# A change to a kernel

A Trainium2 kernel in Tile. Each change is traced through the code before it is run; then its result is given, and at the end why.

## The inputs

From the reference program:

~~~python
D_MODEL = 1024
BATCH = 1
SEQ = 256
DEPTH = 2
N_A = DEPTH // 2
N_B = DEPTH - N_A
N_DENSE = (DEPTH + 1) // 2
N_MOE = DEPTH // 2
CONV_WIDTH = 3
HEAD_DIM = 64
N_HEADS = D_MODEL // (2 * HEAD_DIM)
V_DIM = 2 * HEAD_DIM
D_FF = 256 * ((8 * D_MODEL // 3 + 255) // 256)
N_EXPERTS = 8
TOP_K = 2
D_FF_EXPERT = 7 * D_MODEL // 2
Q_BLOCK = 128
EPS = 1e-6
kernel_name = "yoco_shortconv_diffattn_moe"
_drawn_inputs = setup_inputs
def setup_inputs(seed: int = 0) -> dict:
    key = jax.random.key(seed)
    ks = jax.random.split(key, 24)
    D = D_MODEL
    f32 = jnp.float32
    def nrm(k, shape, scale):
        return jax.random.normal(k, shape, f32) * scale
    def gain(k, shape):
        return 1.0 + 0.02 * jax.random.normal(k, shape, f32)
    kv_width = 2 * N_HEADS * HEAD_DIM + N_HEADS * V_DIM
    return {
        "x": jax.random.normal(ks[0], (BATCH, SEQ, D), f32),
        "ln_mix": gain(ks[1], (DEPTH, D)),
        "ln_ffn": gain(ks[2], (DEPTH, D)),
        "conv_w_in": nrm(ks[3], (N_A, D, 3 * D), D ** -0.5),
        "conv_w": nrm(ks[4], (N_A, CONV_WIDTH, D), CONV_WIDTH ** -0.5),
        "conv_w_out": nrm(ks[5], (N_A, D, D), D ** -0.5),
        "ln_kv": gain(ks[6], (D,)),
        "w_kv": nrm(ks[7], (D, kv_width), D ** -0.5),
        "k_norm": gain(ks[8], (HEAD_DIM,)),
        "attn_w_q": nrm(ks[9], (N_B, D, 2 * N_HEADS * HEAD_DIM), D ** -0.5),
        "q_norm": gain(ks[10], (N_B, HEAD_DIM)),
        "lam_params": nrm(ks[11], (N_B, 4, HEAD_DIM), 0.1),
        "sub_norm": gain(ks[12], (N_B, V_DIM)),
        "attn_w_o": nrm(ks[13], (N_B, N_HEADS * V_DIM, D), (N_HEADS * V_DIM) ** -0.5),
        "ffn_w_gu": nrm(ks[14], (N_DENSE, D, 2 * D_FF), D ** -0.5),
        "ffn_w_down": nrm(ks[15], (N_DENSE, D_FF, D), D_FF ** -0.5),
        "router_w": nrm(ks[16], (N_MOE, D, N_EXPERTS), D ** -0.5),
        "moe_w_gu": nrm(ks[17], (N_MOE, N_EXPERTS, D, 2 * D_FF_EXPERT), D ** -0.5),
        "moe_w_down": nrm(ks[18], (N_MOE, N_EXPERTS, D_FF_EXPERT, D), D_FF_EXPERT ** -0.5),
    }
def setup_inputs(seed=0):
    import zlib
    import numpy as np
    out = dict(_drawn_inputs(seed))
    spreads = {}
    factors = {'ln_kv': 2.851, 'k_norm': 4.676, 'q_norm': 2.86, 'sub_norm': 3.72}
    for name, (base, spread) in spreads.items():
        noise = np.random.default_rng([zlib.crc32(name.encode()), seed]).standard_normal(out[name].shape)
        drawn = base * np.exp(spread * noise) if base else spread * noise
        out[name] = __import__('jax').numpy.asarray(drawn.astype(out[name].dtype))
    for name, factor in factors.items():
        out[name] = (out[name] * factor).astype(out[name].dtype)
    return out
~~~

## The kernel

This version passes the check below. Parts that the changes do not touch are left out, as marked.

~~~python
import math
from contextlib import ExitStack
from functools import partial
import concourse.bass as bass
import concourse.tile as tile
from concourse import mybir
from concourse._compat import with_exitstack
from concourse.masks import make_identity
F32 = mybir.dt.float32
F32R = mybir.dt.float32r
I32 = mybir.dt.int32
AF = mybir.ActivationFunctionType
ALU = mybir.AluOpType
AX = mybir.AxisListType
PSUM = bass.MemoryType.PSUM
P = 128
EPS = 1e-6
# ... lines 18 to 26 stand in the diff
    68, 40, 53.02, 52, 70, 56, 63.01, 56.01, 64, 66.02, 72.01, 71, 75.02, 75.04, 75.05, 75.06, 76, 81.02, 86, 90.01,
    89, 98, 72, 81.01, 92.01, 100, 76.01, 83, 82.01, 93, 92, 98.01, 96.01, 103, 103.01, 105.01, 105, 118, 10, 10.01,
    11, 17.01, 17, 19, 20, 21, 27.02, 31, 27.03, 31.02, 31.01, 33, 37, 37.01, 41.01, 41.02, 48, 48.02, 48.01, 48.03,
    53, 53.01, 61, 63, 63.02, 63.03, 64.01, 66.01, 66, 67, 75, 75.01, 78, 79, 79.01, 81, 82, 83.01, 89.01, 90, 94,
    94.01, 94.02, 94.03, 95, 96, 105.02, 111, 111.01, 111.03, 111.02, 111.04, 114, 114.01]
ROUTE = [
# ... lines 33 to 40 stand in the diff
          ffn_w_down, router_w, moe_w_gu, moe_w_down, out):
    nc = tc.nc
    D = x.shape[2]
    KD = D // P
    NT = x.shape[1] // P
# ... lines 46 to 51 stand in the diff
    small = ctx.enter_context(tc.tile_pool(name="small", bufs=4))
    psum = ctx.enter_context(tc.tile_pool(name="psum", bufs=4, space=PSUM))
    split = ctx.enter_context(tc.tile_pool(name="split", bufs=SPLIT))
    rawp = ctx.enter_context(tc.tile_pool(name="raw", bufs=RAW))
    hTp = ctx.enter_context(tc.tile_pool(name="hT", bufs=3))
    pairs = ctx.enter_context(tc.tile_pool(name="pairs", bufs=PAIRS))
    rooms = ctx.enter_context(tc.tile_pool(name="rooms", bufs=ROOMS))
    n_ = [0]
    def nm(s):
        n_[0] += 1
        return f"{s}_{n_[0]}"
    def room(*dims, dt=F32, pool=rooms):
        t = pool.tile([P, 2048], F32, tag="raw", name=nm("room"))
        t = t.bitcast(dt) if dt is not F32 else t
        names = "abc"[:len(dims)]
        spec = f"p ({' '.join(names)}) -> p {' '.join(names)}"
        return t[:, :math.prod(dims)].rearrange(spec, **dict(zip(names, dims)))
    def bank(tag="B"):
        return psum.tile([P, 512], F32, tag=tag, name=nm("ps" + tag))
    def bank3(tag="B"):
        return bank(tag).rearrange("p (a b) -> p a b", b=P)
    def col_src(w, c0, n):
        return w.rearrange("(k p) n -> p k n", p=P)[:, :, c0:c0 + n]
    def row_src(w, r0, n):
        return w[r0:r0 + n].rearrange("(k p) n -> p k n", p=P)
    def load(src, pieces=1, pool=None):
        if not isinstance(src, tuple):
            m = src.shape[1] // 2
            src = (src[:, :m], src[:, m:])
        got = []
        for part in src:
            a, b = part.shape[1:]
            v = room(a, b, pool=pool() if pool else rawp)
            s = a // pieces
            for i in range(pieces):
                nc.sync.dma_start(v[:, i * s:(i + 1) * s], part[:, i * s:(i + 1) * s])
            got += [v[:, i] for i in range(a)]
        return got
    def in_split():
        return [split.tile([P, 1024], F32R, tag=i, name=nm(i)) for i in ("hi", "lo")]
    def in_room():
        r = room(2, 1024, dt=F32R, pool=pairs)
        return r[:, 0], r[:, 1]
    places = [[in_room] * 4, [in_split] * 4]
    def quarter(v, g, place):
        n, b = len(v), v[0].shape[1]
        hi, lo = place()
        got = [tuple(i[:, j * b:(j + 1) * b] for i in (hi, lo)) for j in range(n)]
        whole = bass.AP(tensor=v[0].tensor, offset=v[0].offset, ap=[v[0].ap[0], [1, n * b]])
        def to_hi(j=None):
            if j is None and g is None:
                nc.scalar.activation(hi[:, :n * b], whole, AF.Copy)
            else:
                for j in range(n) if j is None else [j]:
                    nc.scalar.activation(got[j][0], v[j], AF.Copy, scale=1.0 if g is None else g[:, j:j + 1])
        def to_lo(j=None, by=nc.vector):
            if j is None and g is None:
                nc.vector.tensor_sub(lo[:, :n * b], whole, hi[:, :n * b].bitcast(F32))
# ... lines 110 to 117 left out
    def quarters(v, g=None):
        places.append(places.pop(0))
        per = max(1, 1024 // v[0].shape[1])
        return [quarter(v[i:i + per], None if g is None else g[:, i:i + per], place)
                for i, place in zip(range(0, len(v), per), places[0])]
    def halves(v, g=None, fine=False, pool=()):
        got = []
        for q, hi, lo in quarters(v, g):
            for j in range(len(q)) if fine else [None]:
                hi(j)
                lo(j, nc.gpsimd if len(got) + (j or 0) in pool else nc.vector)
            got += q
        return got
    def mm3(ps, xh, xl, wh, wl, first, last):
        nc.tensor.matmul(ps, xh, wh, start=first, stop=False)
        nc.tensor.matmul(ps, xl, wh, start=False, stop=False)
        nc.tensor.matmul(ps, xh, wl, start=False, stop=last)
    def run_at(at, i):
        for p, f in at:
            if p == i:
                f()
    def cols(ps, xT, w, outer="k", at=()):
        n = len(w)
        w0 = w[0][0].shape[1]
        ts_ = range(len(ps))
        order = [(t, k) for k in range(n) for t in ts_] if outer == "k" else [(t, k) for t in ts_ for k in range(n)]
        for i, (t, k) in enumerate(order):
            run_at(at, i)
            xh, xl = xT(t)
            mm3(ps[t][:, :w0], xh[:, k], xl[:, k], *w[k], k == 0, k == n - 1)
    def rows(acc, aT, w, first, last, outer="all", f0=0, at=(), cuts=CUTS):
        n = len(w)
        ts_, hs_ = range(len(acc)), range(len(cuts))
        if outer == "all":
            seq = [(t, h, k) for k in range(n) for t in ts_ for h in hs_]
        else:
            hs = [(h, k) for h in hs_ for k in range(n)]
            ks = [(h, k) for k in range(n) for h in hs_]
            seq = [(t, h, k) for t in ts_ for h, k in (ks if outer[t] == "k" else hs)]
        for i, (t, h, k) in enumerate(seq):
            run_at(at, i)
            c, m = cuts[h]
            s = slice(c, c + m)
            wh, wl = (i[:, s] for i in w[k])
            mm3(acc[t][h][:, :m], aT[t][0][:, f0 + k], aT[t][1][:, f0 + k], wh, wl,
                first and k == 0, last and k == n - 1)
    xs = [const.tile([P, D], F32, tag=f"x{t}", name=f"x{t}") for t in range(NT)]
# ... lines 165 to 179 left out
    for i, src in ((0, k_norm), (1, q_norm[0])):
# ... lines 181 to 185 left out
    ident = const.tile([P, P], F32, tag="ident", name="ident")
# ... lines 187 to 189 left out
    def turned(rows_, name):
        n = rows_.shape[0]
        got = const.tile([P, n], F32, tag=name, name=name)
# ... lines 193 to 197 left out
    for _ in range(WARM):
# ... lines 199 to 206 left out
        nc.vector.tensor_reduce(ls, lpm, axis=AX.X, op=ALU.add)
# ... lines 208 to 212 left out
    def rstd_of(ss, n, scale, pre=None):
        r = small.tile([P, 16], F32, tag="rstd", name=nm("rstd"), bufs=6)[:, :n]
# ... lines 215 to 217 left out
        nc.gpsimd.tensor_scalar(r, ss, scale, EPS, op0=ALU.mult, op1=ALU.add)
# ... lines 219 to 222 left out
    def evac(hi, lo, ps):
        nc.scalar.activation(hi, ps, AF.Copy)
        nc.vector.tensor_sub(lo, ps, hi.bitcast(F32))
    def evac_by(hi, lo, ps, g):
        nc.scalar.activation(hi, ps, AF.Copy, scale=g)
        nc.vector.scalar_tensor_tensor(lo, ps, g, hi.bitcast(F32), op0=ALU.mult, op1=ALU.subtract)
# ... lines 229 to 232 left out
    def new_T():
        return tuple(hTp.tile([P, KD, P], F32R, tag="hT" + i, name=nm("hT" + i)) for i in "hl")
    def untransposed(t):
        return t.rearrange("p k n -> p (k n)")
# ... lines 237 to 241 left out
    class Norm:
        def __init__(self):
            self.hT, self.r = {}, {}
        def half(self, t, b, acc=None):
# ... lines 246 to 256 left out
        def turn(self, t, b, acc=None):
            def run():
                with tc.high_priority():
                    self.half(t, b, acc)
            return run
# ... lines 262 to 266 left out
    N = Norm()
# ... lines 268 to 272 left out
    nc.sync.dma_start(lp, bass.AP(tensor=lam_params.tensor, offset=lam_params.offset, ap=[[0, P], [64, 4], [1, 64]]))
# ... lines 274 to 277 left out
    def in_tile(c0, at=(), v=None):
        ps = [bank("A") for _ in range(NT)]
# ... lines 280 to 303 left out
        got = [bc_[:, i, t] for t in range(NT)]
# ... lines 305 to 307 left out
    at = [(CONV[0], N.turn(1, 0)), (CONV[1], N.turn(1, 1)), (CONV[2], N.rms(0)), (CONV[3], N.rms(1))]
# ... lines 309 to 322 left out
        at = [(3, conv(h, 0, u)), (6, conv(h, 1, u))]
    late_consts()
    acc = accs()
    rows(acc, zT, halves(load(row_src(conv_w_out[0], 0, 512))), True, False, "hh", 0,
         at=[(2, conv(1, 0, u)), (4, conv(1, 1, u))])
    N = Norm()
    rows(acc, zT, halves(load(row_src(conv_w_out[0], 512, 512))), False, True, "hh", 4,
         at=[(10, N.turn(0, 0, acc)), (12, N.turn(0, 1, acc))])
    def glu_T(a, n, ah, al):
        m = n // P
        pt = bank3()
        for k in range(m):
            nc.tensor.transpose(pt[:, k], a[:, k * P:(k + 1) * P], ident)
        ah, al = (i.rearrange("p (k n) -> p k n", n=P) for i in (ah, al))
        evac(ah[:, :m], al[:, :m], pt[:, :m])
        return ah, al
# ... lines 339 to 343 left out
    pend = None
    for gi, (f, n) in enumerate(groups):
        pg = [bank() for _ in range(NT)]
        v = halves(load(col_src(ffn_w_gu[0], f, n)), g_ffn0)
        if gi == 0:
            cols(pg, N.of, v, "t", [(1, N.turn(1, 0, acc)), (3, N.turn(1, 1, acc)), (8, N.rms(0)),
                                    (12, N.rms(1))])
            acc = accs()
# ... lines 352 to 358 left out
        pu = [bank() for _ in range(NT)]
# ... lines 360 to 363 left out
        aT = []
# ... lines 365 to 367 left out
        if pend:
            rows(acc, pend[0], halves(load(row_src(ffn_w_down[0], pend[1], pend[2]))), gi == 1, False,
                 at=[(4, turn_act)])
        else:
            turn_act()
        pend = (aT, f, n)
    N2 = Norm()
    rows(acc, pend[0], halves(load(row_src(ffn_w_down[0], pend[1], pend[2]))), False, True, "hh",
         at=[(10, N2.turn(0, 0, acc)), (12, N2.turn(0, 1, acc))])
    N = N2
    places[:] = [[in_split] * 4]
    local = ctx.enter_context(tc.tile_pool(name="local", bufs=2, reuse_waits="tile"))
# ... lines 380 to 391 left out
    class Normed:
        def __init__(self, ps, groups, width, pre):
            self.ps, self.groups, self.width = ps, groups, width
            sq_[0] += 1
            sq = misc[:, 0, sq_[0] % 2 * 512:sq_[0] % 2 * 512 + 512]
            nc.scalar.activation(sq, ps, AF.Square)
            ss = small.tile([P, 8], F32, tag="gss", name=nm("gss"))[:, :groups]
            nc.vector.tensor_reduce(ss, sq.rearrange("p (g w) -> p g w", w=width), axis=AX.X, op=ALU.add)
            self.r = rstd_of(ss, groups, 1.0 / width, pre)
        def scale(self):
# ... lines 402 to 406 left out
        def turn(self, g, hi, lo):
            pt = bank3()
            for k in range(4):
                nc.tensor.transpose(pt[:, k], self.kn[:, k * P:(k + 1) * P], ident)
            evac_by(hi, lo, pt, g)
    class Heads:
        def __init__(self, ps, g, room):
            self.ps, self.g, self.n = ps, g, {}
            self.h, self.l = room[:, 0], room[:, 1]
# ... lines 416 to 419 left out
        def scale(self, t):
            return lambda: self.n[t].scale()
        def turn(self, t):
            s = slice(t * P, (t + 1) * P)
            return lambda: self.n[t].turn(self.g, self.h[:, :, s], self.l[:, :, s])
    def value(ps, t, room):
        return lambda: evac_by(room[:, 2 * t], room[:, 2 * t + 1], ps[t], N.r[t])
    class Softmax:
        def __init__(self, q, k, t):
            self.q, self.k, self.t, self.nk = q, k, t, (t + 1) * P
            self.mx = small.tile([P, 8], F32, tag="mx", name=nm("mx"))
            self.sm = {}
        def scores(self, h0, n):
            q, k, nk = self.q, self.k, self.nk
            qs = slice(self.t * P, (self.t + 1) * P)
            def run():
                ps = [bank(), bank()]
# ... lines 437 to 441 left out
                for h in range(h0, h0 + n):
                    for c in range(2):
                        s = weights[self.t][:, h, c]
                        nc.vector.tensor_tensor_reduce(
                            out=s, in0=ps[c][:, (h - h0) * nk:(h - h0 + 1) * nk], in1=mask[:, 2 * P - nk:],
                            scale=1.0, scalar=-3.0e38, op0=ALU.add, op1=ALU.max,
# ... lines 448 to 465 left out
        def combine(self):
            c = self.c
            p0, p1 = (weights[self.t][:, :, i] for i in range(2))
            for h in range(4):
                nc.scalar.activation(self.sm[h, 1], self.sm[h, 1], AF.Copy, scale=c[:, h:h + 1])
            nc.gpsimd.tensor_tensor(p0, p0, p1, op=ALU.add)
        def turn(self):
            n = self.t + 1
            self.ph, self.pl = probs[self.t][:, 0], probs[self.t][:, 1]
            for b in range(n):
                pt = bank3()
                for j in range(4):
                    h, kb = divmod(4 * b + j, n)
                    nc.tensor.transpose(pt[:, j], self.sm[h, 0][:, kb * P:(kb + 1) * P], ident)
                evac(self.ph[:, 4 * b:4 * b + 4], self.pl[:, 4 * b:4 * b + 4], pt)
    mixed = {}
    def mix(sm, v, i):
        def run():
            n = sm.t + 1
            po = bank()
            for h in range(4):
                s = slice(h * P, (h + 1) * P)
                for kb in range(n):
                    vh, vl = v[:, 2 * kb], v[:, 2 * kb + 1]
                    mm3(po[:, s], sm.ph[:, h * n + kb], sm.pl[:, h * n + kb], vh[:, s], vl[:, s],
                        kb == 0, kb == n - 1)
            mixed[i, sm.t] = Normed(po, 4, P, sm.r)
        return run
    def out_s(i, t):
        return lambda: mixed[i, t].scale()
    def out_T(i, t):
        return lambda: mixed[i, t].turn(g_o, oT[t][0][:, 4 * i:4 * i + 4], oT[t][1][:, 4 * i:4 * i + 4])
    wq = attn_w_q[0]
    src = [(w_kv, 0, g_kv), (wq, 0, g_mix1), (w_kv, 512, g_kv), (wq, 512, g_mix1), (w_kv, D, g_kv),
           (w_kv, D + 512, g_kv)]
    ps_ = [[bank("A") for _ in range(NT)] for _ in src]
    w_ = [quarters(load(col_src(w, c, 512)), g) for w, c, g in src]
    w_ += [quarters(load(row_src(attn_w_o[0], f, 512))) for f in (0, 512)]
# ... lines 504 to 506 left out
    oT = [new_T() for _ in range(NT)]
    def part(i, j, f):
        return lambda: w_[i][j][f]()
    events = (
        N.turn(1, 0, acc), N.turn(1, 1, acc), N.rms(0), N.rms(1),
        k0.norm(0), k0.norm(1), k0.scale(0), k0.turn(0), k0.scale(1), k0.turn(1),
        q0.norm(0), q0.norm(1), q0.scale(0), q0.turn(0), q0.scale(1), q0.turn(1),
        s00.scores(0, 4), s00.join, s00.combine, s01.scores(0, 2), s01.scores(2, 2), s01.join, s01.combine,
        s00.turn, s01.turn,
        k1.norm(0), k1.norm(1), k1.scale(0), k1.turn(0), k1.scale(1), k1.turn(1),
        q1.norm(0), q1.norm(1), q1.scale(0), q1.turn(0), q1.scale(1), q1.turn(1),
        s10.scores(0, 4), s10.join, s10.combine, s11.scores(0, 2), s11.scores(2, 2), s11.join, s11.combine,
        s10.turn, s11.turn,
        value(ps_[4], 0, v0), value(ps_[4], 1, v0), value(ps_[5], 0, v1), value(ps_[5], 1, v1),
        mix(s00, v0, 0), mix(s01, v0, 0), out_s(0, 0), out_T(0, 0), out_s(0, 1), out_T(0, 1),
        mix(s10, v1, 1), mix(s11, v1, 1), out_s(1, 0), out_T(1, 0), out_s(1, 1), out_T(1, 1),
        *(part(i, j, f) for i in range(1, 8) for j in range(4) for f in (1, 2)))
    events = list(zip(ATTENTION, events))
    def at(i):
        n = {8: 16, 10: 16}.get(i, 1)
        return [((math.floor(p) - 16 * i) // n, f) for p, f in sorted(events, key=lambda e: e[0])
# ... lines 528 to 553 stand in the diff
                   allow_small_or_imprecise_dtypes=True)
    ones = local.tile([P, P], F32, tag="ones", name="ones", bufs=1)
    nc.gpsimd.memset(ones, 1.0)
    tri = local.tile([P, P], F32, tag="tri", name="tri", bufs=1)
    nc.gpsimd.affine_select(tri, ones, pattern=[[1, P]], compare_op=ALU.is_ge, fill=0.0, base=-1,
                            channel_multiplier=-1)
    lower = local.tile([P, NE, NE], F32, tag="lower", name="lower", bufs=1)
    nc.gpsimd.memset(lower, 1.0)
    nc.gpsimd.affine_select(lower, lower, pattern=[[1, NE], [-1, NE]], compare_op=ALU.is_ge, fill=0.0,
                            base=-1, channel_multiplier=0)
    hh = [untransposed(i) for i in new_T()]
    hl = room(NT, D, dt=F32R)
    hl = [hl[:, t] for t in range(NT)]
    hf = [untransposed(i).bitcast(F32) for i in new_T()]
    posm = local.tile([P, NT, NE], F32, tag="posm", name="posm", bufs=1)
    gate = local.tile([P, NT, NE], F32, tag="gate", name="gate", bufs=1)
    class Route:
        def __init__(self, t):
            self.t, self.xg = t, {}
            self.hf = hf[t].rearrange("p (k n) -> p k n", n=P)
            self.ss = small.tile([P, 2], F32, tag="ss2", name=nm("ss"))
        def residual(self, b):
            residual(acc2, self.t, b)
        def gain(self, b):
            s = slice(b * 512, b * 512 + 512)
            self.xg[b] = local.tile([P, 512], F32, tag="act", name=nm("xg"))
            nc.vector.tensor_mul(self.xg[b], xs[self.t][:, s], g_row[b])
        def high(self, b):
            s = slice(b * 512, b * 512 + 512)
            nc.scalar.activation(hh[self.t][:, s], self.xg[b], AF.Copy)
        def low(self, b):
            s = slice(b * 512, b * 512 + 512)
            nc.vector.tensor_sub(hl[self.t][:, s], self.xg[b], hh[self.t][:, s].bitcast(F32))
        def turn(self, b):
            self.pt = bank3()
            for k in range(4):
                nc.tensor.transpose(self.pt[:, k], xs[self.t][:, (4 * b + k) * P:(4 * b + k + 1) * P], ident)
        def turned(self, b):
            nc.scalar.activation(self.hf[:, 4 * b:4 * b + 4], self.pt, AF.Copy)
        def rms(self):
            for b in range(2):
                nc.scalar.activation(hf[0][:, :512], xs[self.t][:, b * 512:b * 512 + 512], AF.Square,
                                     accum_out=self.ss[:, b:b + 1])
            nc.gpsimd.tensor_tensor(self.ss[:, 0:1], self.ss[:, 0:1], self.ss[:, 1:2], op=ALU.add)
            self.rstd = rstd_of(self.ss[:, 0:1], 1, 1.0 / D)
        def products(self, b):
            if b == 0:
                self.pl = bank()
            for k in range(4 * b, 4 * b + 4):
                nc.tensor.matmul(self.pl[:, :NE], self.hf[:, k], wr[:, k], start=k == 0, stop=k == KD - 1)
        def choose(self):
            self.lg = pl = small.tile([P, NE], F32, tag="lg", name=nm("lg"))
            nc.vector.tensor_copy(pl, self.pl[:, :NE])
            other = pl[:, None, :].to_broadcast([P, NE, NE])
            own = pl[:, :, None].to_broadcast([P, NE, NE])
            gt = small.tile([P, NE, NE], F32, tag="gt", name=nm("gt"), bufs=2)
            nc.vector.tensor_tensor(gt, other, own, op=ALU.is_gt)
            eq = small.tile([P, NE, NE], F32, tag="eq", name=nm("eq"), bufs=2)
            nc.vector.tensor_tensor(eq, other, own, op=ALU.is_equal)
            nc.vector.tensor_mul(eq, eq, lower)
            nc.vector.tensor_add(gt, gt, eq)
            rank = small.tile([P, NE], F32, tag="rank", name=nm("rank"))
            nc.vector.tensor_reduce(rank, gt, axis=AX.X, op=ALU.add)
            self.sel = local.tile([P, NE], F32, tag=f"sel{self.t}", name=nm("sel"), bufs=1)
            nc.vector.tensor_scalar(self.sel, rank, 2.0, None, op0=ALU.is_lt)
        def place(self):
            pp = bank()
            for t in range(self.t + 1):
                nc.tensor.matmul(pp[:, :NE], tri if t == self.t else ones, way[t].sel, start=t == 0, stop=t == self.t)
            self.pp = pp
        def placed(self):
            pp = self.pp
            nc.vector.scalar_tensor_tensor(posm[:, self.t], pp[:, :NE], 1.0, self.sel, op0=ALU.add, op1=ALU.mult)
        def gates(self):
            nc.vector.tensor_scalar(self.lg, self.lg, self.rstd, None, op0=ALU.mult)
            mx = small.tile([P, 1], F32, tag="lmx", name=nm("lmx"))
            nc.vector.tensor_reduce(mx, self.lg, axis=AX.X, op=ALU.max, negate=True)
            self.e = small.tile([P, NE], F32, tag="e", name=nm("e"))
            nc.scalar.activation(self.e, self.lg, AF.Exp, bias=mx)
        def gated(self):
            e = self.e
            nc.vector.tensor_mul(e, e, self.sel)
            es = small.tile([P, 1], F32, tag="es", name=nm("es"))
            nc.vector.tensor_reduce(es, e, axis=AX.X, op=ALU.add)
            nc.vector.reciprocal(es, es)
# ... lines 639 to 687 stand in the diff
        for i in range(6):
            cols(ps_[i], N.of, of_(i), "t", at(i))
        fetch(2)
        g_row = [local.tile([P, 512], F32, tag="a" + i, name=nm("g_row"), bufs=1) for i in "hl"]
# ... lines 692 to 707 stand in the diff
            *(f for w in way for f in (w.rms, w.choose, w.place, w.placed, w.gates, w.gated)),
# ... lines 709 to 841 stand in the diff
        'moe_w_down']
_OUTS = [((1, 256, 1024), 'float32')]
def kernel(**inputs):
    import numpy as _np
    import concourse.bacc as _bacc
    import concourse.tile as _tile
    from concourse import mybir as _mybir
# ... lines 849 to 851 left out
    for name in _INS:
        a = _np.ascontiguousarray(inputs[name])
        arrays[f"in_{name}_dram"] = a
        args.append(nc.dram_tensor(f"in_{name}_dram", a.shape, _mybir.dt.from_np(a.dtype), kind="ExternalInput").ap())
    for i, (shape, dtype) in enumerate(_OUTS):
        dt = _mybir.dt.from_np(_np.dtype(dtype))
        args.append(nc.dram_tensor(f"out_{i}_dram", shape, dt, kind="ExternalOutput").ap())
# ... lines 859 to 861 left out
    got = tuple(r.results[0][f"out_{i}_dram"] for i in range(len(_OUTS)))
    return got[0]
~~~

## The check

Each version is built for the chip and then run in the instruction-level simulator with its race detector on. The run must end, and the outputs must be finite and agree with the reference within bounds. A version can fail by a data race, a semaphore race, a deadlock, NaN or inf, wrong values, a read of memory that it has not written, or a refusal by the build. The simulator fills memory that was never written with NaN and refuses most reads of bytes that still belong to an earlier tile. Tile gives a tile its slot at its first write; tiles of one tag take their slots in the order in which the code first writes them, while other ready work may be reordered; a deadlock over slots is found when the kernel is built.

## Change 1, to the kernel above

~~~diff
--- before.py
+++ after.py
@@ -18,9 +18,10 @@
 NEG = -1e30
 CUTS = [(0, 512), (512, 512)]
 SPLIT, RAW, ROOMS, PAIRS = 4, 5, 7, 5
-ORDER = "BBYYYXXXXBBXXBYY"
+ORDER = "BBYYYXXXBBXXBYYSSSS"
 WARM, N_WARM = 14, 6
-AT_ONCE, GF = 2, 2
+GROUP, GROUPS, AT_ONCE = 32, 3, 2
+SLOTS = GROUP * GROUPS
 CONV = [6, 7, 10, 13]
 ATTENTION = [
     0, 4, 7, 15, 9, 19.01, 21.01, 27.01, 26, 26.01, 27, 32.01, 32, 34, 39, 41, 42, 44, 49, 46, 46.01, 54, 55, 75.03,
@@ -33,8 +34,7 @@
     121, 124, 124.05, 124.01, 124.06, 124.03, 124.09, 124.08, 122, 124.02, 122.01, 125, 124.04, 125.02, 124.07, 128,
     125.01, 128.02, 126, 128.11, 126.01, 128.13, 125.04, 128.03, 127, 128.04, 128.05, 128.06, 133, 125.03, 128.01,
     128.09, 135, 144, 128.17, 128.18, 128.21, 128.23, 128.22, 133.01, 128.1, 128.26, 128.12, 128.14, 128.15, 128.16,
-    128.27, 128.28, 130, 132.01, 128.33, 128.34, 130.01, 134, 121.01, 128.08, 128.24, 128.25, 128.19, 120, 126.02,
-    126.03, 128.3, 128.35, 128.07, 128.2, 128.29, 128.31, 128.32, 128.36, 129, 132]
+    128.27, 128.28, 130, 132.01, 128.33, 128.34, 130.01, 134, 121.01, 128.08, 128.24, 128.25, 128.19, 120]
 @with_exitstack
 def trunk(ctx: ExitStack, tc: tile.TileContext, x, ln_mix, ln_ffn, conv_w_in, conv_w, conv_w_out,
           ln_kv, w_kv, k_norm, attn_w_q, q_norm, lam_params, sub_norm, attn_w_o, ffn_w_gu,
@@ -46,6 +46,7 @@
     NE = moe_w_gu.shape[1]
     FE = moe_w_down.shape[2]
     F = ffn_w_down.shape[1]
+    PE, ACT, DVE = mybir.EngineType.PE, mybir.EngineType.Activation, mybir.EngineType.DVE
     LAM_INIT = 0.8 - 0.6 * math.exp(-0.3)
     assert NT == 2 and KD == 8
     const = ctx.enter_context(tc.tile_pool(name="const", bufs=1))
@@ -528,26 +529,48 @@
                 if 16 * i <= p < 16 * i + 16]
     def of_(i):
         return [p for q in w_[i] for p in q[0]]
-    fe = list(range(0, FE, 512))
-    steps = [(e, f) for e in range(NE) for f in fe]
-    def moe_tiles(e, f):
-        return ([col_src(moe_w_gu[0, e], c + f, 512) for c in (0, FE)], row_src(moe_w_down[0, e], f, 512))
-    srcs = []
-    for i, step in enumerate(steps):
-        srcs += moe_tiles(*step)[0] + ([moe_tiles(*steps[i - 1])[1]] if i else [])
-    last = moe_tiles(*steps[-1])[1]
-    ends = [(0, 512), (512, 256), (768, 256)]
-    srcs.append(tuple(last[:, :, c:c + n] for c, n in ends))
+    chunks = [(f, min(1024, FE - f)) for f in range(0, FE, 1024)]
     ring, ahead = [0], []
-    def next_raw():
-        i = ring[0] % len(ORDER)
+    def new_room():
+        i = ORDER[ring[0] % len(ORDER)]
         ring[0] += 1
-        return {"X": rooms, "Y": pairs, "B": rawp}[ORDER[i]]
+        if i == "S":
+            return [split.tile([P, 1024], F32R, tag=j, name=nm(j)).bitcast(F32) for j in ("hi", "lo")], None
+        whole = room(2, 1024, pool={"X": rooms, "Y": pairs, "B": rawp}[i])
+        return [whole[:, j] for j in range(2)], whole
+    def gate_up_rooms(w, f, n):
+        src = w.rearrange("(k p) (two n) -> k p two n", p=P, two=2)[:, :, :, f:f + n]
+        if n == 1024:
+            return [[src[k][:, i] for i in range(2)] for k in range(KD)], [src[k] for k in range(KD)]
+        return [[src[k + i] for i in range(2)] for k in range(0, KD, 2)], [None] * (KD // 2)
+    def down_rooms(w, f, n):
+        src = w[f:f + n].rearrange("(r i p) n -> r p i n", p=P, i=2)
+        return [[src[r][:, i] for i in range(2)] for r in range(n // 256)], [src[r] for r in range(n // 256)]
+    def load_room(parts, both):
+        halves_, whole = new_room()
+        if both is not None and whole is not None:
+            nc.sync.dma_start(whole, both)
+        else:
+            for h, src in zip(halves_, parts):
+                nc.sync.dma_start(h.rearrange("p (a b) -> p a b", a=src.shape[1]) if len(src.shape) == 3 else h, src)
+        return halves_
+    def expert_rooms(gu, down):
+        todo = [(list(zip(*gate_up_rooms(gu, f, n))), list(zip(*down_rooms(down, f, n)))) for f, n in chunks]
+        return todo
+    def in_order(experts_):
+        got, late_ = [], []
+        for gu, down in experts_:
+            for g, d in expert_rooms(gu, down):
+                got += g + late_
+                late_ = d
+        return got + late_
+    srcs = in_order([(moe_w_gu[0, e], moe_w_down[0, e]) for e in range(NE)])
     def fetch(n):
         for _ in range(min(n, len(srcs))):
-            ahead.append(load(srcs.pop(0), pool=next_raw))
-    def next_tile():
-        fetch(1)
+            ahead.append(load_room(*srcs.pop(0)))
+    def next_room():
+        if not ahead:
+            fetch(1)
         return ahead.pop(0)
     iota = local.tile([P, P], F32, tag="iota", name="iota", bufs=1)
     nc.gpsimd.iota(iota, pattern=[[1, P]], base=1, channel_multiplier=0,
@@ -639,49 +662,62 @@
             nc.vector.tensor_scalar(gate[:, self.t], e, es, None, op0=ALU.mult)
     way = [Route(t) for t in range(NT)]
     class Gather:
-        def __init__(self, pos, tag="B"):
-            self.pos, self.tag = pos, tag
+        def __init__(self, pos, banks=None, at_once=4):
+            self.pos, self.banks, self.n = pos, banks, at_once
             self.oh, self.ps = [], {}
-            self.xe = new_T()
+            self.xe = xe_[0]
+            xe_.append(xe_.pop(0))
         def one_hot(self, t):
-            o = local.tile([P, P], F32R, tag="oh", name=nm("oh"))
-            nc.vector.tensor_scalar(o, iota, self.pos[t], None, op0=ALU.is_equal)
+            o = local.tile([P, SLOTS], F32R, tag="oh", name=nm("oh"))
+            nc.vector.tensor_scalar(o, iota[:, :SLOTS], self.pos[t], None, op0=ALU.is_equal)
             self.oh.append(o)
         def products(self, b, t):
+            n = self.n
             if t == 0:
-                self.ps[b] = bank(self.tag)[:, :AT_ONCE * P].rearrange("p (j s) -> p j s", s=P)
-            for j in range(AT_ONCE):
+                ps = self.banks[b // n % 2] if self.banks else bank("A")
+                self.ps[b] = ps[:, :n * SLOTS].rearrange("p (j s) -> p j s", s=SLOTS)
+            for j in range(n):
                 for i, part in enumerate((hh[t], hl[t])):
                     nc.tensor.matmul(self.ps[b][:, j], part[:, (b + j) * P:(b + j + 1) * P], self.oh[t],
-                                     start=t + i + j == 0, stop=t == NT - 1 and i == 1 and j == AT_ONCE - 1)
+                                     start=t + i + j == 0, stop=t == NT - 1 and i == 1 and j == n - 1)
         def out(self, b):
-            evac(*(i[:, b:b + AT_ONCE] for i in self.xe), self.ps[b])
-        def back(self):
+            if b // self.n % 2:
+                nc.vector.tensor_copy(self.xe[:, b:b + self.n], self.ps[b])
+            else:
+                nc.scalar.activation(self.xe[:, b:b + self.n], self.ps[b], AF.Copy)
+        def back(self, pb):
             back = local.tile([P, NT * P], F32R, tag="back", name=nm("back"))
-            pb = bank()
             oh = [o.bitcast(F32) for o in self.oh]
             for t in range(NT):
-                nc.tensor.transpose(pb[:, t * P:(t + 1) * P], oh[t], ident)
-            nc.scalar.activation(back, pb[:, :NT * P], AF.Copy)
+                nc.tensor.transpose(pb[:SLOTS, t * P:(t + 1) * P], oh[t], ident)
+            nc.scalar.activation(back[:SLOTS], pb[:SLOTS, :NT * P], AF.Copy)
+            n = NT * P
             for t in range(NT):
-                nc.tensor.matmul(pb[:, 256:257], oh[t], way[t].rstd, start=t == 0, stop=t == NT - 1)
-            r = small.tile([P, 1], F32, tag="re", name=nm("re"))
-            nc.vector.tensor_copy(r, pb[:, 256:257])
+                nc.tensor.matmul(pb[:SLOTS, n:n + 1], oh[t], way[t].rstd, start=t == 0, stop=t == NT - 1)
+            own = small.tile([P, 1], F32, tag="own", name=nm("own"))
+            nc.vector.tensor_copy(own[:SLOTS], pb[:SLOTS, n:n + 1])
+            n += 1
+            for g in range(GROUPS):
+                nc.tensor.matmul(pb[:, n + g:n + g + 1], every[:SLOTS, g], own[:SLOTS], start=True, stop=True)
+            r = small.tile([P, GROUPS], F32, tag="re", name=nm("re"))
+            nc.vector.tensor_copy(r, pb[:, n:n + GROUPS])
             return self.xe, back, r
         def steps(self, slots, e):
             def some(b):
                 for t in range(NT):
                     self.products(b, t)
                 self.out(b)
-            return [lambda: [self.one_hot(t) for t in range(NT)], *(partial(some, b) for b in range(0, KD, AT_ONCE)),
-                    lambda: slots.update({e: self.back()})]
+            return [lambda: [self.one_hot(t) for t in range(NT)], *(partial(some, b) for b in range(0, KD, self.n)),
+                    lambda: slots.update({e: self.back(self.banks[0])})]
     def pos_of(e):
         return [posm[:, t, e:e + 1] for t in range(NT)]
+    keep = room(2, 1024).rearrange("p a b -> p (a b)")
+    xe_ = [keep[:, i * KD * SLOTS:(i + 1) * KD * SLOTS].rearrange("p (k s) -> p k s", s=SLOTS) for i in range(2)]
+    every = keep[:, 2 * KD * SLOTS:2 * KD * SLOTS + GROUPS * P].rearrange("p (g n) -> p g n", n=P)
     acc2 = accs()
-    PE, ACT, DVE = mybir.EngineType.PE, mybir.EngineType.Activation, mybir.EngineType.DVE
     with tc.manual_schedule(engines={PE, ACT, DVE}):
         W0, W1 = way
-        g0 = Gather(pos_of(0), "A")
+        g0 = Gather(pos_of(0), at_once=AT_ONCE)
         for q in w_[0]:
             q[1]()
             q[2]()
@@ -692,16 +728,12 @@
         for b in range(2):
             nc.sync.dma_start(g_row[b], bass.AP(tensor=ln_ffn.tensor, offset=ln_ffn[1].offset + b * 512,
                                                 ap=[[0, P], [1, 512]]))
-        fetch(6)
-        v_first = next_tile()
+        fetch(18)
         rows(acc2, oT, of_(6), True, False, "hk", 0, at(6))
-        first = quarters(v_first)
         def warm():
             pw = bank()
             for _ in range(3):
                 nc.tensor.transpose(pw[:, :P], ident, ident)
-        def piece(i, f, *a):
-            return lambda: first[i][f](*a)
         events += sorted(zip(ROUTE, (
             *(partial(f, b) for w in way for f in (w.residual, w.gain, w.high, w.low, w.turn, w.turned, w.products)
               for b in range(2)),
@@ -709,133 +741,161 @@
             *(partial(g0.one_hot, t) for t in range(NT)),
             *(partial(g0.products, b, t) for t in range(NT) for b in range(0, KD, AT_ONCE)),
             *(partial(g0.out, b) for b in range(0, KD, AT_ONCE)),
-            *[warm] * N_WARM, *(piece(i, 1) for i in range(4)), *(piece(i, 2, j) for i in range(4) for j in range(2)))),
+            *[warm] * N_WARM)),
             key=lambda e: e[0])
         rows(acc2, oT, of_(7), False, True, "kh", 4, at(7))
         run_at(at(8), 0)
-        pg = bank()
-        cols([pg], lambda t: g0.xe, [p for i in first for p in i[0]], at=at(9))
-        run_at(at(10), 0)
-    def scatter(acc, back, gates):
-        y = [untransposed(i) for i in new_T()]
-        def take():
-            for h in range(2):
-                evac(*(i[:, h * 512:h * 512 + 512] for i in y), acc[h])
-        return [take, *(partial(add, y, back, gates, h * 512, 512, t) for h in range(2) for t in range(NT))]
-    def add(y, back, gates, c, n, t):
-        po = bank()[:, :n]
-        for i, part in enumerate(y):
-            nc.tensor.matmul(po, back[:, t * P:(t + 1) * P], part[:, c:c + n], start=i == 0, stop=i == 1)
-        x_ = xs[t][:, c:c + n]
-        nc.vector.scalar_tensor_tensor(x_, po, gates[t], x_, op0=ALU.mult, op1=ALU.add)
+        for _, f in at(9):
+            f()
+    gu_ = [bank("A") for _ in range(GROUPS)]
+    misc_ = [bank("A"), bank("B")]
+    acc_ = [bank("B") for _ in range(GROUPS)]
+    for g in range(GROUPS):
+        nc.gpsimd.tensor_copy(every[:, g].rearrange("p (j s) -> p j s", s=GROUP),
+                              ident[:, None, g * GROUP:(g + 1) * GROUP].to_broadcast([P, P // GROUP, GROUP]))
+    a_ = [local.tile([P, 512], F32, tag="a" + i, name=nm("a" + i), bufs=1) for i in "hl"]
+    aT_e = local.tile([P, 4, GROUPS, 64], F32, tag="aTe", name="aTe", bufs=1)
+    H = P // 2
+    def a_of(g):
+        return a_[g // 2][H * (g % 2):H * (g % 2) + H]
+    class Expert:
+        def __init__(self, xe, back, r, gates):
+            self.xe, self.back, self.r, self.gates = xe, back, r, gates
+        def gate_up(self, n, rooms_of, at=()):
+            h = n // 2
+            i = 0
+            for _ in range(8 * n // 1024):
+                r = rooms_of()
+                run_at(at, i)
+                i += 1
+                for k in ([i - 1] if n == 1024 else [2 * i - 2, 2 * i - 1]):
+                    for g in range(GROUPS):
+                        x = self.xe[:, k, g * GROUP:(g + 1) * GROUP]
+                        for j in range(4):
+                            if n == 1024:
+                                w = r[j // 2][:, j % 2 * h:j % 2 * h + h]
+                            else:
+                                w = r[k % 2][:, j * h:j * h + h]
+                            nc.tensor.matmul(gu_[g][32 * j:32 * j + 32, :h], x, w, start=k == 0, stop=k == KD - 1)
+        def act(self, n):
+            h = n // 2
+            for g in range(GROUPS):
+                s = local.tile([P, 512], F32, tag="act", name=nm("act"))
+                nc.scalar.activation(s[H:, :h], gu_[g][:H, :h], AF.Silu, scale=self.r[:H, g:g + 1])
+                nc.vector.scalar_tensor_tensor(a_of(g)[:, :h], gu_[g][H:, :h], self.r[H:, g:g + 1], s[H:, :h],
+                                               op0=ALU.mult, op1=ALU.mult)
+        def turn(self, n):
+            m = n // 256
+            for c in range(m):
+                ps = misc_[c // 2][:, c % 2 * 256:c % 2 * 256 + 192]
+                for i in range(2):
+                    p = P if i == 0 else H
+                    nc.tensor.transpose(ps[:, i * P:i * P + p], a_[i][:p, c * P:(c + 1) * P], ident[:p, :p])
+            for b in range(m // 2):
+                ps = misc_[b].rearrange("p (c s) -> p c s", c=2)[:, :, :192]
+                dst = aT_e[:, 2 * b:2 * b + 2].rearrange("p c g s -> p c (g s)")
+                if b:
+                    nc.vector.tensor_copy(dst, ps)
+                else:
+                    nc.scalar.activation(dst, ps, AF.Copy)
+        def down(self, n, rooms_of, first, last):
+            m = n // 256
+            for i in range(m):
+                r = rooms_of()
+                for g in range(GROUPS):
+                    for j in range(4):
+                        b, c = divmod(2 * i + j % 2, m)
+                        nc.tensor.matmul(acc_[g][32 * j:32 * j + 32], aT_e[:, c, g, b * GROUP:(b + 1) * GROUP],
+                                         r[j % 2][:, j // 2 * 512:j // 2 * 512 + 512],
+                                         start=first and i == 0, stop=last and i == m - 1)
+        def take(self):
+            y = room_y()
+            for n in range(2):
+                for g in range(GROUPS):
+                    to = y[g * GROUP:(g + 1) * GROUP, n * 512:(n + 1) * 512]
+                    nc.scalar.activation(to, acc_[g][64 * n:64 * n + 32], AF.Copy)
+                    nc.vector.tensor_add(to, acc_[g][64 * n + 32:64 * n + 64], to)
+            self.y = [untransposed(i)[:SLOTS] for i in new_T()]
+            for n in range(2):
+                s = slice(n * 512, n * 512 + 512)
+                evac(self.y[0][:, s], self.y[1][:, s], y[:, s])
+        def add(self, h, t):
+            po = misc_[t]
+            s = slice(h * 512, h * 512 + 512)
+            for i, part in enumerate(self.y):
+                nc.tensor.matmul(po, self.back[:SLOTS, t * P:(t + 1) * P], part[:, s], start=i == 0, stop=i == 1)
+            nc.vector.scalar_tensor_tensor(xs[t][:, s], po, self.gates[t], xs[t][:, s], op0=ALU.mult, op1=ALU.add)
+    def room_y():
+        return untransposed(hTp.tile([P, KD, P], F32R, tag="hTh", name=nm("y"))).bitcast(F32)[:SLOTS]
     def store(c=0, n=D):
         for t in range(NT):
             queue = nc.scalar if t and c + n == D else nc.sync
             queue.dma_start(out[0, t * P:(t + 1) * P, c:c + n], xs[t][:, c:c + n])
-    def experts(todo, slots, tile_of, gates, pg_first=None, late=None):
-        acc, pend, later = {}, None, []
-        def some():
-            if later:
-                later.pop(0)()
-        def aT_of(a):
-            return glu_T(a, 512, *(local.tile([P, 512], F32R, tag="a" + i, name=nm("a" + i), bufs=1) for i in "hl"))
-        def cuts(e):
-            return ends if e == steps[-1][0] else CUTS
-        def down(aT, at=()):
-            _, e, f = pend
-            if f == 0:
-                acc[e] = [[bank("A") for _ in cuts(e)]]
-            rows(acc[e], [aT], halves(tile_of(), fine=bool(at)), f == 0, f == fe[-1], "k", at=at, cuts=cuts(e))
-            if f == fe[-1]:
-                take, *adds = scatter(acc.pop(e)[0], slots.pop(e)[1], gates(e))
-                take()
-                later.extend([lambda: None, *adds])
-            else:
-                some()
-        def finish(a, aT, e):
-            aTs = []
-            while later:
-                some()
-            with tc.manual_schedule(engines={PE, ACT, DVE}):
-                down(aT, [(5, lambda: aTs.append(glu_T(a, 512, *(untransposed(i)[:, :512] for i in new_T()))))])
-                acc_, back, g = acc.pop(e)[0], slots.pop(e)[1], gates(e)
-                y = [untransposed(i) for i in new_T()]
-                v = tile_of()
-                parts = [halves(v[4 * i:4 * i + 4], fine=True, pool=(2,)) for i in range(len(ends))]
-                def adds(i):
-                    for t in range(NT):
-                        add(y, back, g, *ends[i], t)
-                    store(*ends[i])
-                for i, (c, n) in enumerate(ends):
-                    for k in range(4):
-                        mm3(acc_[i][:, :n], aTs[0][0][:, k], aTs[0][1][:, k], *parts[i][k], False, k == 3)
-                    if i == 2:
-                        adds(0)
-                    evac(*(j[:, c:c + n] for j in y), acc_[i][:, :n])
-                adds(1)
-                adds(2)
-        for e, f in todo:
-            if pg_first and (e, f) == todo[0]:
-                pg = pg_first
-            else:
-                pg = bank()
-                cols([pg], lambda t: slots[e][0], halves(tile_of()))
-            a = local.tile([P, 512], F32, tag="act", name=nm("act"))
-            nc.scalar.activation(a, pg, AF.Silu, scale=slots[e][2])
+    def experts(todo, slots, rooms_of, gates, late=None):
+        seq = [(e, i) for e in todo for i in range(len(chunks))]
+        pend, later, ex = None, [], {}
+        for e, i in seq:
+            n = chunks[i][1]
+            if i == 0:
+                ex[e] = Expert(*slots.pop(e), gates(e))
+            at = [(2 + j, later.pop(0)) for j in range(min(5, len(later)))] if n == 1024 else []
+            ex[e].gate_up(n, rooms_of, at)
+            ex[e].act(n)
             if pend:
-                aT = aT_of(pend[0])
-            some()
-            pu = bank()
-            cols([pu], lambda t: slots[e][0], halves(tile_of(), fine=(e, f) == steps[-1]))
-            nc.vector.scalar_tensor_tensor(a, pu, slots[e][2], a, op0=ALU.mult, op1=ALU.mult)
-            if (e, f) == steps[-1]:
-                return finish(a, aT, e)
-            if pend:
-                down(aT)
+                pe, pi = pend
+                ex[pe].down(chunks[pi][1], rooms_of, pi == 0, pi == len(chunks) - 1)
+                if pi == len(chunks) - 1:
+                    x = ex.pop(pe)
+                    x.take()
+                    later += [partial(x.add, h, t) for h in range(2) for t in range(NT)]
             elif late:
                 late()
-            some()
-            pend = (a, e, f)
-            if f == fe[GF] and 0 <= e < NE - 1:
-                later.extend(Gather(pos_of(e + 1)).steps(slots, e + 1))
-        down(aT_of(pend[0]))
-        while later:
-            some()
+            ex[e].turn(n)
+            pend = e, i
+            if i == 1 and e >= 0 and e < NE - 1:
+                later += Gather(pos_of(e + 1), misc_).steps(slots, e + 1)
+        pe, pi = pend
+        ex[pe].down(chunks[pi][1], rooms_of, pi == 0, True)
+        x = ex.pop(pe)
+        x.take()
+        for h in range(2):
+            for t in range(NT):
+                x.add(h, t)
     slots = {}
-    slots[0] = g0.back()
     most_i = small.tile([P, 1], I32, tag="mosti", name="most_i", bufs=1)
     def late():
-        pc = bank()
+        pc = misc_[0]
         for t in range(NT):
             nc.tensor.matmul(pc[:, :NE], ones, way[t].sel, start=t == 0, stop=t == NT - 1)
         most = small.tile([P, 1], F32, tag="most", name="most", bufs=1)
         nc.vector.tensor_reduce(most, pc[:, :NE], axis=AX.X, op=ALU.max)
         nc.vector.tensor_copy(most_i, most)
-    experts(steps, slots, next_tile, lambda e: [gate[:, t, e:e + 1] for t in range(NT)], pg, late)
+    with tc.manual_schedule(engines={PE, ACT, DVE}):
+        slots[0] = g0.back(misc_[1])
+        experts(range(NE), slots, next_room, lambda e: [gate[:, t, e:e + 1] for t in range(NT)], late)
+        store()
     n_most = nc.values_load(most_i[:1, :1], min_val=0, max_val=NT * P)
-    with tc.If(n_most > P):
-        ctr = small.tile([P, 1], F32, tag="ctr", name="ctr", bufs=1)
-        nc.vector.memset(ctr, 1.0)
-        with tc.For_i(0, NE, 1) as i:
-            me = small.tile([P, NE], F32, tag="me", name="me", bufs=1)
-            nc.vector.tensor_scalar(me, iota[:, :NE], ctr, None, op0=ALU.is_equal)
-            nc.vector.tensor_scalar(ctr, ctr, 1.0, None, op0=ALU.add)
-            pg_ = small.tile([P, 2, NT, NE], F32, tag="pg", name="pg_", bufs=1)
-            for j, src in enumerate((posm, gate)):
-                nc.vector.tensor_tensor(pg_[:, j], src, me[:, None, :].to_broadcast([P, NT, NE]), op=ALU.mult)
-            one = small.tile([P, 2, NT], F32, tag="one", name="one", bufs=1)
-            nc.vector.tensor_reduce(one, pg_, axis=AX.X, op=ALU.add)
-            nc.vector.tensor_scalar(one[:, 0], one[:, 0], -float(P), None, op0=ALU.add)
-            gu, down = (w[0, bass.ds(i, 1)].rearrange("o d n -> (o d) n") for w in (moe_w_gu, moe_w_down))
-            todo = []
-            for j, f in enumerate(fe):
-                todo += [col_src(gu, f, 512), col_src(gu, FE + f, 512)] + ([row_src(down, f - 512, 512)] if j else [])
-            todo.append(row_src(down, fe[-1], 512))
-            slots = {}
-            for step in Gather([one[:, 0, t:t + 1] for t in range(NT)]).steps(slots, -1):
-                step()
-            experts([(-1, f) for f in fe], slots,
-                    lambda: load(todo.pop(0), pool=next_raw), lambda e: [one[:, 1, t:t + 1] for t in range(NT)])
+    with tc.If(n_most > SLOTS):
+        for first in range(SLOTS, NT * P, SLOTS):
+            ctr = small.tile([P, 1], F32, tag="ctr", name=nm("ctr"), bufs=1)
+            nc.vector.memset(ctr, 1.0)
+            with tc.For_i(0, NE, 1) as i:
+                me = small.tile([P, NE], F32, tag="me", name=nm("me"), bufs=1)
+                nc.vector.tensor_scalar(me, iota[:, :NE], ctr, None, op0=ALU.is_equal)
+                nc.vector.tensor_scalar(ctr, ctr, 1.0, None, op0=ALU.add)
+                pg_ = small.tile([P, 2, NT, NE], F32, tag="pg", name=nm("pg_"), bufs=1)
+                for j, src in enumerate((posm, gate)):
+                    nc.vector.tensor_tensor(pg_[:, j], src, me[:, None, :].to_broadcast([P, NT, NE]), op=ALU.mult)
+                one = small.tile([P, 2, NT], F32, tag="one", name=nm("one"), bufs=1)
+                nc.vector.tensor_reduce(one, pg_, axis=AX.X, op=ALU.add)
+                nc.vector.tensor_scalar(one[:, 0], one[:, 0], -float(first), None, op0=ALU.add)
+                gu, down = (w[0, bass.ds(i, 1)].rearrange("o d n -> (o d) n") for w in (moe_w_gu, moe_w_down))
+                todo = in_order([(gu, down)])
+                slots = {}
+                for step in Gather([one[:, 0, t:t + 1] for t in range(NT)], misc_).steps(slots, -1):
+                    step()
+                experts([-1], slots, lambda: load_room(*todo.pop(0)),
+                        lambda e: [one[:, 1, t:t + 1] for t in range(NT)])
         store()
 _INS = ['x', 'ln_mix', 'ln_ffn', 'conv_w_in', 'conv_w', 'conv_w_out', 'ln_kv', 'w_kv', 'k_norm', 'attn_w_q',
         'q_norm', 'lam_params', 'sub_norm', 'attn_w_o', 'ffn_w_gu', 'ffn_w_down', 'router_w', 'moe_w_gu',
~~~

### Trace

1. Hunks in order.
 - Constants: `ORDER` becomes 19 letters with four `S`; `GROUP, GROUPS` = 32, 3; `SLOTS` = 96.
 - `ROUTE` is shorter, since the 12 `piece` events go.
 - `PE, ACT, DVE` move up.
 - Loader: `new_room`, `load_room`, `in_order` and `fetch` take one 2x1024 room per entry, from `rooms`, `pairs`, `rawp` or `split` (tags "hi" and "lo").
 - `Gather`: 96 slots, fp32 `xe` inside a permanent room `keep`, plus the matrix `every`.
 - First manual schedule: `fetch(6)` becomes `fetch(18)`; `first` and its `cols` go.
 - Experts: `gu_`, `misc_`, `acc_` fixed banks, class `Expert`, column-tiled fp32 matmuls.
 - Overflow: `tc.If(n_most > SLOTS)` loops `first` over 96 and 192.

2. PSUM banks. Tags A and B have 4 buffers each. `gu_` takes 3 A, `misc_` 1 A and 1 B, `acc_` 3 B, so 8 in all. After these lines, does anything call `bank()`? `late`, `back`, `turn` and `add` all use `misc_`, and Gathers after `g0` are given `misc_`. No later tile waits for a bank that never frees.

3. `gate_up`, n = 1024. Eight rooms, k = i-1. k = 0 writes `gu_[g][0:32]`, `[32:64]` from the gate half `r[0]`, and `[64:96]`, `[96:128]` from `r[1]`, with `start=k == 0`. Do the four starts clear one another? The Trainium skill's PSUM page makes the zero region bank x written quadrant, and each j owns one quadrant, so they do not. n = 512 (f = 3072): four rooms, k = 0,1 to 6,7, h = 256, and `r[k % 2][:, j * h:...]` gives gate at j = 0,1 and up at j = 2,3. Indices agree.

4. `act` and `turn`. Silu reads partitions 0..63 and writes `s[64:]`; the product reads PSUM from 64, and the scalar and `s` from 64. The two SBUF starts match. `turn` with m = 4 writes 192 columns at 0 and 256 of each misc bank; g = 2 sits in columns 128..191, as `aT_e` expects. With m = 2, only `misc_[0]` is used.

5. `down`. The row block is 2i + j%2. For i = 3, j = 1, m = 4: 7 gives b = 1, c = 3, feature 512 + 384 = 896, matching row block 7. `take` adds quadrants 0 and 1 for the left half, 2 and 3 for the right. The sum is right, and the add has one PSUM and one SBUF input.

6. `Gather`. 4 x 96 = 384 columns fits a bank. `keep`: 2 x 768 + 384 = 1920 of 2048. `back` writes columns 0..255, 256, then 257..259; column 256 is copied to `own`, which the next matmuls read, before their start flags matter. `every[k, g, m]` is ident[k, 32g + m%32]: `r` for partition m is slot 32g + m%32. `every` is written by the GpSimd copy before `slots[0] = g0.back(misc_[1])`. Legal and initialised.

7. Tag hTh has 3 buffers: `hh` holds one, `y` one, `self.y[0]` one. `y` frees after `evac`, so the next expert can proceed.

8. How many rooms are fetched in the first schedule? An unchanged `fetch(2)` stands after the six `cols`, then comes `fetch(18)`: 20 entries. Letters 0..18 are B B Y Y Y X X X B B X X B Y Y S S S S, and entry 19 is B again. Counts: X 5, Y 5, S 4, B 6 with RAW 5. The sixth B waits for entry 0, consumed in `experts`. Everything needed earlier was issued ahead of that DMA, so this B alone does no harm. X: 5 + `hl` + `keep` = 7 = ROOMS.

9. The S entries: `split.tile([P, 1024], F32R, tag=j, ...)` for "hi" and "lo". SPLIT = 4. Who else uses these tags? `places[:] = [[in_split] * 4]` precedes `w_`, so every quarter of `w_[0]` to `w_[7]` takes one "hi" and one "lo" of the same pool, with the slot given at first write by `part(i, j, 1)` and `part(i, j, 2)`.

10. Where do those writes stand relative to the fetch? The last 16 entries of `ATTENTION` are 89.01, 90, 94, 94.01, 94.02, 94.03, 95, 96 for `w_[6]` and 105.02, 111, 111.01, 111.03, 111.02, 111.04, 114, 114.01 for `w_[7]`. `at(i)` covers 16i to 16i+15, so `cols` 0..5 run events below 96. Before the fetches come all four "hi" of `w_[6]` and three "lo"; the fourth "lo", at 96, comes in `rows(..., of_(6), ..., at(6))`, after them. All of `w_[7]` comes after too.

11. Run tag "lo". Code order of first writes: `w_[6]` q0, q1, q2, then S0, S1, S2, S3, then `w_[6]` q3, then `w_[7]`. Four slots: q0, q1, q2 hold three, and S0 takes the fourth once `w_[5]`'s last quarter is free. S1 needs a slot of `w_[6]`. Order "hk" for t = 0 is h0 with k = 0..3, so its fourth product reads q3's lo. q0 is still needed later, for h1 and for t = 1. Could q0 be released first? No: PE order is fixed by `manual_schedule(engines={PE, ACT, DVE})`, and its later readers stand behind k = 3. Could q3's lo be written ahead of S1? First writes within one tag keep code order, so no.

12. The S tiles themselves leave only when read by `next_room()` in `experts`, at entries 15..18, on the same PE stream behind both `rows`. The cycle is: q3 lo waits for S1..S3 and for a slot; S1 waits for q0's release; q0 waits for PE to pass k = 3; PE waits for q3 lo.

13. Independently, tag "hi": after `w_[6]`'s four come S0..S3, filling all 4 slots, and `w_[7]` q0 at 105.02 would need one. `rows(..., of_(7), ...)` needs it before any expert matmul can free an S tile. This second cycle does not depend on fractional event placement.

14. Did the earlier version have it? Its ring held only X, Y, B, and `first = quarters(v_first)` wrote its split tiles through `piece` events of `ROUTE`; no DMA tile sat in `split` ahead of `w_[7]`. So the hazard comes with the S letters together with a fetch of 20.

15. Weighing: the arithmetic, flags and operands traced close cleanly. The slot cycle on `split` is the same on every schedule, because the orders involved are fixed. The forecast is that the build finds the slots deadlocked.

Verdict before the run: it deadlocks (chance of passing: 8 in 100).

### Result

The version deadlocked.

~~~text
DeadlockException: Deadlock detected!
Tile room_525_3423 (needed by I-3424, InstDMACopy from kernel.py::552) is waiting for a slot of tag 'raw' of pool 'pairs' (bufs=5); all of that tag's slots are held by room_314_2355, room_513_3399, room_514_3401, room_515_3403, room_524_3421.
Tile room_519_3411 (needed by I-3412, InstDMACopy from kernel.py::552) is waiting for a slot of tag 'raw' of pool 'raw' (bufs=5); all of that tag's slots are held by room_389_2448, room_398_2458, room_399_2460, room_509_3391, room_510_3393.
Tile hi_526_3425 (needed by I-3427, InstDMACopy from kernel.py::555) is waiting for a slot of tag 'hi' of pool 'split' (bufs=4); all of that tag's slots are held by hi_390_2450, hi_392_2452, hi_394_2454, hi_396_2456.
Tile lo_529_3430 (needed by I-3432, InstDMACopy from kernel.py::555) is waiting for a slot of tag 'lo' of pool 'split' (bufs=4); all of that tag's slots are held by lo_391_2451, lo_393_2453, lo_395_2455, lo_527_3426.
If the tiles on a line above must be live at the same time, raise bufs= for their tag or give some of them another tag.
  line 919, in kernel: with _tile.TileContext(nc, schedule_with_timeline_sim=True) as tc:
~~~

## Trying a fix

Steps 9 to 13 found it. hi_390 to hi_396 and lo_391 to lo_395 are quarters of `w_[6]`; lo_527 is the first S entry. hi_526 and lo_529 wait ahead of the last lo and of `w_[7]`. The five S and B entries must follow `w_[7]`'s last split write.

~~~diff
--- before.py
+++ after.py
@@ -729,5 +729,5 @@
             nc.sync.dma_start(g_row[b], bass.AP(tensor=ln_ffn.tensor, offset=ln_ffn[1].offset + b * 512,
                                                 ap=[[0, P], [1, 512]]))
-        fetch(18)
+        fetch(13)
         rows(acc2, oT, of_(6), True, False, "hk", 0, at(6))
         def warm():
@@ -745,4 +745,5 @@
             key=lambda e: e[0])
         rows(acc2, oT, of_(7), False, True, "kh", 4, at(7))
+        fetch(5)
         run_at(at(8), 0)
         for _, f in at(9):
~~~

Entries 0 to 14 hold no S, so the last `w_[6]` lo and all of `w_[7]` take split slots first. The S entries then wait only for quarters whose readers precede the experts. The waiting rooms of `raw` and `pairs` should free in order, and X 5 with `hl` and `keep` still fits ROOMS 7. The main risk is a second fault in the new expert matmuls or overflow loop, never yet run. Chance of passing: 76 in 100.

The patched version passed the check.

The run confirms the patch, which was not run on a chip. It cures the fault and keeps all 20 entries fetched ahead of the experts. It gives up only some room for early loading: five entries are fetched later in the code. "The five S and B entries must follow" holds for the four S entries; the B entry takes no `split` slot. The second hunk was not tested alone, and a pass does not show that the overflow loop executed.

## Why change 1 failed

Tile has the tiles of one tag first written in code order, so where the tag has too few slots for those that must be live at the same time, a tile that the fixed PE order needs soon must not stand behind prefetched tiles that are released only later. Before the change the ring drew from `rooms`, `pairs` and `rawp` alone, and the pieces of `first` entered `split` behind `w_[7]`. No fetched entry could therefore hold back a quarter.

On a chip. The build stops while the instructions are being ordered, so no program exists and nothing reaches a chip.

The trace in hindsight. The forecast before the first run was right. Steps 9 to 12 decided it, and the message shows tag "lo" as step 11 derived it. Tag "hi" waits too, but behind the four tiles of `w_[6]`, whose readers the "lo" cycle holds up. Step 13's own cycle, with S tiles in all four "hi" slots, was not reached, so the message does not test it. Step 9 is wrong in one detail: `w_[0]` is written by `q[1]()` and `q[2]()`, and only `w_[1]` to `w_[7]` by `part`, which changes nothing in the cycle. Step 8 is incomplete: its count of Y 5 ignores room_314, which already held a `pairs` slot, and it discusses the sixth B while room_519, the third B, already waits. The patched version still fetches the entries of room_519 and room_525 before the two `rows` calls and passes, so neither wait was a fault by itself. Its sum of 5, `hl` and `keep` rests on left-out lines about other rooms. The failing run does not test the arithmetic of steps 3 to 6; the passing run bears it out within the check's bounds.

To carry over. When a prefetch is deepened or its ring gains a pool, list the tiles of each tag in first-write order up to the last prefetched entry, and check that no tile needed before the prefetched data is consumed has its first write behind them with too few slots.
